# A change to a kernel

A Trainium2 kernel in raw Bass. Each change is traced through the code before it is run; then its result is given, and at the end why.

## The inputs

From the reference program:

~~~python
D_MODEL = 1024
BATCH = 1
SEQ = 512
DEPTH = 2
DEC_BATCH = 8
DEC_SEQ = 1
PAST_LEN = 4096
PAGE_SIZE = 128
N_MIXERS = 2
N_ML = (DEPTH + 1) // 2
N_GD = DEPTH // 2
N_MEM = 256
D_FF = 2816
FFN_RES = 0.5
EPS = 1e-6
ML_HEADS = 4
ML_DV = D_MODEL // ML_HEADS
ML_DQK = ML_DV // 2
ML_CHUNK = 64
ML_PROJ = 2 * ML_HEADS * ML_DQK + 2 * D_MODEL + 2 * ML_HEADS
GD_HEADS = 8
GD_DK = 128
GD_DV = D_MODEL // GD_HEADS
GD_CONV = 4
GD_CHUNK = 64
GD_QKV = 2 * GD_HEADS * GD_DK + GD_HEADS * GD_DV
GD_PROJ = GD_QKV + GD_HEADS * GD_DV + 2 * GD_HEADS
XA_HEADS = 4
XA_DH = D_MODEL // XA_HEADS
kernel_name = 'hybrid_mlstm_gdn_macaron_memory_step'
~~~

The reference program's inputs, by name, type and shape:

~~~text
x_prompt: float32 [1, 512, 1024]
x_sample: float32 [8, 1, 1024]
mem_prompt: float32 [1, 256, 1024]
cache_mem_k: float32 [2, 8, 256, 4, 256]
cache_mem_v: float32 [2, 8, 256, 4, 256]
state_mlstm_C: float32 [1, 8, 4, 128, 256]
state_mlstm_n: float32 [1, 8, 4, 128]
state_mlstm_m: float32 [1, 8, 4]
state_gdn_S: float32 [1, 8, 8, 128, 128]
state_gdn_conv: float32 [1, 8, 3, 3072]
g_ffn1: float32 [2, 1024]
ffn1_w_gate: float32 [2, 1024, 2816]
ffn1_w_up: float32 [2, 1024, 2816]
ffn1_w_down: float32 [2, 2816, 1024]
g_mix: float32 [2, 1024]
ml_w_in: float32 [1, 1024, 3080]
ml_b_i: float32 [1, 4]
ml_b_f: float32 [1, 4]
ml_g_head: float32 [1, 1024]
ml_w_out: float32 [1, 1024, 1024]
gd_w_in: float32 [1, 1024, 4112]
gd_conv_w: float32 [1, 4, 3072]
gd_a_log: float32 [1, 8]
gd_dt_bias: float32 [1, 8]
gd_g_out: float32 [1, 128]
gd_w_out: float32 [1, 1024, 1024]
g_xattn: float32 [2, 1024]
g_mem: float32 [2, 1024]
xa_w_q: float32 [2, 1024, 1024]
xa_w_k: float32 [2, 1024, 1024]
xa_w_v: float32 [2, 1024, 1024]
xa_w_o: float32 [2, 1024, 1024]
g_ffn2: float32 [2, 1024]
ffn2_w_gate: float32 [2, 1024, 2816]
ffn2_w_up: float32 [2, 1024, 2816]
ffn2_w_down: float32 [2, 2816, 1024]
g_final: float32 [1024]
~~~

## The kernel

This version passes the check below. Parts that the changes do not touch are left out, as marked.

~~~python
from contextlib import ExitStack, contextmanager
import concourse.bass as bass
from concourse import mybir
ALU = mybir.AluOpType
ACT = mybir.ActivationFunctionType
AX = mybir.AxisListType
F32 = mybir.dt.float32
F32R = mybir.dt.float32r
BF16 = mybir.dt.bfloat16
P = 128
D = 1024
KC = D // P
# ... lines 13 to 21 left out
NMEM = 256
MT = NMEM // P
XH = 4
XD = D // XH
MLH = 4
MLQ = 512
GH = 8
EPS = 1e-6
TB = LP // P
BIG = 1e30
class Own:
    def __init__(self, eng, sem):
        self.eng, self.sem, self.base, self.k, self.i, self.per = eng, sem, 0, 0, None, 0
    def link(self, ins):
        self.k += 1
        ins.then_inc(self.sem, 1)
        n = self.base + self.k
        self.eng.wait_ge(self.sem, n if self.i is None else self.i * self.per + n)
    @contextmanager
    def loop(self, count, per):
        self.base, self.k, self.per = self.base + self.k, 0, per
# ... lines 43 to 46 left out
        self.base, self.k, self.i = self.base + count * per, 0, None
class Steps:
    def __init__(self, sem, names):
        self.sem, self.n, self.at = sem, len(names), {x: k + 1 for k, x in enumerate(names)}
        assert len(self.at) == self.n
        self.told = 0
    def done(self, ins, *name, r=0):
        assert self.told % self.n + 1 == self.at[name], (name, self.told)
        self.told += 1
        ins.then_inc(self.sem, 1)
    def wait(self, eng, *name, r=0):
        eng.wait_ge(self.sem, r * self.n + self.at[name])
def halves(ap):
    return ap.rearrange("p (a b) -> p a b", a=2)
def program(nc, a, o):
    with ExitStack() as ctx:
        def sb(name, shape, dt=F32):
            return ctx.enter_context(nc.sbuf_tensor(name, shape, dt))
        def sem(name):
            return ctx.enter_context(nc.semaphore(name))
        x = sb("x", [P, KC, T])
        base_xg = nc.sbuf_base
# ... lines 69 to 81 left out
        tmp = sb("tmp", [P, 3, T + 4])
        two = sb("two", [72, NS])
        two_r = sb("two_r", [40, NS], F32R)
        ident_r = sb("ident_r", [40, 40], F32R)
        ident = sb("ident", [P, P])
# ... lines 87 to 93 stand in the diff
        msq = sb("msq", [TG, NTG])
        rtok = sb("rtok", [TG, NTG])
        small = sb("small", [P, 16])
        gm_raw = sb("gm_raw", [P, KC, P])
        base_keep = nc.sbuf_base
        keep = sb("keep", [P, 952])
        base = nc.sbuf_base
# ... lines 101 to 104 left out
            def put(name, shape, dt=F32):
                n = 4
                for k in shape[1:]:
                    n *= k
                t = nc.alloc_sbuf_tensor_at(name, shape, dt, offset=at[0])
                at[0] += (n + 31) // 32 * 32
                assert at[0] <= start + room, (name, at[0] - start - room)
                return t
# ... lines 113 to 136 left out
        ACC = ctx.enter_context(nc.psum_tensor("ACC", [P, 4, 512], F32))
        M = ctx.enter_context(nc.psum_tensor("M", [P, 4, 512], F32))
# ... lines 139 to 205 left out
        def ffn(which, l, gain_after):
            g = a[f"ffn{which}_w_gate"][l].rearrange("(k p) (n c) -> n p k c", p=P, c=P)
            u = a[f"ffn{which}_w_up"][l].rearrange("(k p) (n c) -> n p k c", p=P, c=P)
            dn = a[f"ffn{which}_w_down"][l].rearrange("(h k p) (n c) -> n h p k c", p=P, c=P, h=2)
# ... lines 210 to 260 left out
        put = placed(base, room)
        xin = put("xin", [P, TB, D])
# ... lines 263 to 269 stand in the diff
        put = placed(rest, room - 24 * T * 4)
# ... lines 271 to 278 left out
        put = placed(rest, 16384 + 8192)
# ... lines 280 to 292 left out
        put = placed(base, room)
# ... lines 294 to 313 left out
        put = placed(base_xg, XG)
# ... lines 315 to 317 left out
        put = placed(base, room)
        gp = put("gp", [P, 32, T])
        rest_g = base + 32 * T * 4
        put = placed(rest_g, room - 32 * T * 4)
# ... lines 322 to 325 left out
        put = placed(rest_g, 4 * GH * P * 4)
        la_r, lg_r, sp_r, lb_r, lt_r = [put(n, [GH, T]) for n in ("la_r", "lg_r", "sp_r", "lb_r", "lt_r")]
        put = placed(rest_g, room - 32 * T * 4)
        NT = [put(f"NT{c}", [P, GH, P]) for c in range(TB)]
# ... lines 330 to 333 left out
        XTs = nc.alloc_sbuf_tensor_at("XTs", [P, GH, P], F32, offset=at_yg)
# ... lines 335 to 342 left out
        Xs = nc.alloc_sbuf_tensor_at("Xs", [P, GH, P], F32, offset=base_sq)
# ... lines 344 to 348 left out
        scr_w = nc.dram_tensor("scr_w", (TB, GH, 4, 32, 32), F32).ap()
        scr_x = nc.dram_tensor("scr_x", (TB, GH, 4, 32, 32), F32).ap()
        def D_of(c, g):
            if c == 0:
# ... lines 353 to 361 stand in the diff
        put = placed(base, 16 * T * 4)
# ... lines 363 to 422 left out
        def pe_phase(pe, ph, before={}, mid={}, low={}, second=None, at={}):
# ... lines 424 to 464 left out
        def sp_phase(sp, ph, first=True, others=True, after={}):
            def unit(i, j):
# ... lines 467 to 471 left out
                sp.dma_start(raw[:, j, 0:ph.kn * P].rearrange("p (k c) -> p k c", c=P), ph.src(i, j)).then_inc(w_in[j], 16)
# ... lines 473 to 485 left out
        def act_split(act, ph, i, j, d):
# ... lines 487 to 491 left out
            act.activation(w_hi[:, j % 2, 0:n], raw[:, (j + d) % 4, 0:n], ACT.Copy).then_inc(w_hi_done, 1)
# ... lines 493 to 498 left out
        def split_next(split, eng, ph, j):
# ... lines 500 to 503 left out
            if split is act_split:
                eng.wait_ge(w_in[j - 2], 16 * (u // 4 + 1))
                eng.wait_ge(mm_done, u - 1)
                eng.activation(w_hi[:, s, 0:n], raw[:, j - 2, 0:n], ACT.Copy).then_inc(w_hi_done, 1)
# ... lines 508 to 511 left out
        def act_chunk(act, c, res, gain, ready):
            ready()
            to = fg if gain == "g_final" else xg_hi
            act.activation(to[:, c, :], x[:, c, :], ACT.Copy, scale=gcol(gain, c)).then_inc(xg_hi_done, 1)
# ... lines 516 to 549 left out
        def act_phase(act, ph, after={}, first_write=None, first={}):
# ... lines 551 to 578 left out
        def act_memkv(act, ph, u):
            to = kT if ph.n0 == 0 else vT
# ... lines 581 to 597 left out
        def dve_phase(dve, own, ph, after={}, first={}):
# ... lines 599 to 629 left out
            def unit_step(i, j, last):
# ... lines 631 to 664 left out
                elif ph.kind in ("proj", "projz"):
                    to = {"proj": pm, "projz": gp}[ph.kind]
# ... lines 667 to 711 left out
        def steps(name, names):
            return Steps(sem(name), [n if isinstance(n, tuple) else (n,) for n in names])
# ... lines 714 to 720 left out
        su_pool = steps("su_pool", ["ident", "gm", "const"])
# ... lines 722 to 749 left out
        def loads_of_setup():
            f = [(xin_s[:], a["x_sample"][:, 0, :])]
            at = 0
            for name in ("g_ffn1", "g_mix", "g_xattn", "g_mem", "g_ffn2", "g_final", "ml_g_head"):
                n = KC * (1 if name == "g_final" else a[name].shape[0])
                src = a[name].rearrange("(c p) -> c p", p=P) if name == "g_final" else a[name].rearrange("l (c p) -> (l c) p", p=P)
# ... lines 756 to 768 left out
        def act_loads(act):
            for n, (dst, src) in enumerate(SETUP):
                act.dma_start(dst, src).then_inc(vec_done if n < NVEC else ins_done, 16)
# ... lines 772 to 777 left out
        def pe_setup(pe):
# ... lines 779 to 783 left out
            su_pool.wait(pe, "ident")
# ... lines 785 to 794 left out
        def pe_conv(pe):
            su_pool.wait(pe, "const")
# ... lines 797 to 802 left out
        def dve_setup(dve, own):
# ... lines 804 to 829 left out
            su_pool.wait(dve, "const")
            dve.tensor_copy(two_r[:], two[0:40, :])
            own.link(dve.tensor_copy(ident_r[:], ident[0:40, 0:40]))
        def act_setup(act):
# ... lines 834 to 843 left out
            for c in range(KC):
                act.activation(xg_hi[:, c, :], x[:, c, :], ACT.Copy, scale=gcol("g_ffn1:0", c)).then_inc(xg_hi_done, 1)
# ... lines 846 to 852 left out
        def first_split_act(act, u):
            act.wait_ge(w_in[u], 16)
            act.activation(w_hi[:, u, 0:KC * P], raw[:, u, 0:KC * P], ACT.Copy).then_inc(w_hi_done, 1)
        def first_split_dve(dve, u):
            dve.wait_ge(w_hi_done, u + 1)
# ... lines 858 to 865 stand in the diff
            own.link(pool.memset(mhalf[:], -0.5))
# ... lines 867 to 886 stand in the diff
            ORDER, FIRST, LAST = "1245637", "125637", "1456372"
            SLOT = {"1": 0, "5": 1, "6": 2, "7": 3, "2": 4, "3": 5}
            PAIRS = {"12": slice(0, 5, 4), "57": slice(1, 4, 2), "63": slice(2, 6, 3)}
# ... lines 890 to 1030 left out
            def high(self, act, ph, u, group):
# ... lines 1032 to 1049 left out
                act.activation(self.part(u, group, 0), self.source(u, group), ACT.Copy).then_inc(q_high, 1)
# ... lines 1051 to 1094 left out
            def pe_plain(self, pe, ph, first):
# ... lines 1096 to 1101 left out
                def ready(k):
                    pe.wait_ge(xg_ready, KC * r + k + 1)
# ... lines 1104 to 1170 left out
            def dve_plain(self, dve, own, ph, first):
# ... lines 1172 to 1175 left out
                def up(n):
# ... lines 1177 to 1257 left out
            def down_high(self, act, ph, j):
                dn = ph.next
# ... lines 1260 to 1262 left out
            def down_low(self, dve, ph, j):
                dn = ph.next
# ... lines 1265 to 1321 left out
            def to(self, u, t):
# ... lines 1323 to 1440 left out
                at_dve.done(dve.tensor_scalar(macc, macc, 1.0 / D, EPS, ALU.mult, ALU.add), "ms")
# ... lines 1442 to 1462 left out
        def pe_kv_natural(pe, l, n):
            src = kT if n < 2 else vT
# ... lines 1465 to 1473 left out
            to = natural(n)
# ... lines 1475 to 1504 left out
        def pe_queries(pe, l, phs):
# ... lines 1506 to 1510 left out
            def spread(b):
                if b == 0:
                    at_dve.wait(pe, "q8", r=l)
                if b >= 2:
                    at_dve.wait(pe, "sc", b - 2, r=l)
                for d in range(2):
                    mm = pe.matmul(M[:, 2 * (b % 2) + d, :], two_r[:, b:b + 1].to_broadcast([40, P]),
                                   q40[:, d * 512:(d + 1) * 512], start=True, stop=True)
                at_pe.done(mm, "qb", b)
# ... lines 1520 to 1537 left out
        def pe_attn(pe, l, phs):
            def scores(h):
                if h > 0:
                    at_act.wait(pe, "e", h - 1, r=l)
                for b in range(TB):
                    to, t = M[:, b // 2, (b % 2) * NMEM:(b % 2 + 1) * NMEM], slice(b * P, (b + 1) * P)
# ... lines 1544 to 1548 left out
            def values(b):
# ... lines 1550 to 1553 left out
                for h in range(XH):
                    to, c = ACC[0:NS, 2 + h // 2, (h % 2) * XD:(h % 2 + 1) * XD], slice(h * XD, (h + 1) * XD)
# ... lines 1556 to 1598 left out
        st4 = tmp[:, 0, 0:4]
# ... lines 1600 to 1634 left out
        def dve_scores(dve, own, l):
# ... lines 1636 to 1660 left out
            def spaced():
                at_pe.wait(dve, "pT8", r=l)
                own.link(dve.memset(pd[:], 0.0))
                for m in range(MT):
                    src = ACC[:, 3, m * 32:(m + 1) * 32].rearrange("p (b h) -> p h b", h=XH)
# ... lines 1666 to 1736 left out
        class MLstm:
# ... lines 1738 to 1913 left out
            def spread(self, pe, h):
                ml_pool.wait(pe, "rt", h)
                for b in range(TB):
                    r = self.by_head(self.rt, h)[:, b:b + 1]
                    mm = pe.matmul(M[:, 2, b * P:(b + 1) * P], r.to_broadcast([P, P]), ident[:], start=True, stop=True)
                ml_pe.done(mm, "rb", h)
# ... lines 1920 to 2060 left out
            def dve_hooks(self, dve, own):
# ... lines 2062 to 2103 left out
                def masked(h):
                    dve.wait_ge(ml_mb[h], 16)
                    if h > 0:
                        ml_act.wait(dve, "W", h - 1)
                    ml_dve.done(dve.tensor_tensor(ml_Dg, ml_Mb[h].rearrange("p (b t) -> p b t", b=TB),
                                                  causal[:].unsqueeze(1).to_broadcast([P, TB, P]), ALU.add), "dg", h)
# ... lines 2110 to 2172 left out
                ml_dve.done(dve.scalar_tensor_tensor(n, M[:, 3, 4:8], 1.0 / 256, n, ALU.mult, ALU.add), "ms", h)
# ... lines 2174 to 2246 left out
            def pool(self, pool, own):
# ... lines 2248 to 2250 left out
                def roots(h):
                    ml_dve.wait(pool, "ms", h)
# ... lines 2253 to 2286 left out
        def act_gates(act, hi, n):
            act.wait_ge(g_in, 32 * (n + 1))
            act.activation(hi[:], gm_raw[:], ACT.Copy).then_inc(g_hi, 1)
        def dve_gates(dve, hi, lo, n):
            dve.wait_ge(g_hi, n + 1)
            dve.tensor_tensor(lo[:], gm_raw[:], hi[:].bitcast(F32), ALU.subtract).then_inc(g_split, 1)
# ... lines 2293 to 2312 stand in the diff
        gd_act = steps("gd_act", [("sq", q) for q in range(6)] + ["lg"] + [("sq", q) for q in (6, 7)] + ["rse"]
# ... lines 2314 to 2341 stand in the diff
        gd_wsx = sem("gd_wsx")
        gd_xs = sem("gd_xs")
        gd_ps = sem("gd_ps")
        gd_ld = sem("gd_ld")
        gd_st = sem("gd_st")
        gd_cv = sem("gd_cv")
# ... lines 2348 to 2350 left out
        class Gdn:
            g8 = slice(0, GH)
# ... lines 2353 to 2386 left out
            def sp_blocks(self, sp):
                def diagonal_blocks(c):
                    gd_dve.wait(sp, "nt", c)
                    for b in range(4):
                        r = slice(32 * b, 32 * b + 32)
                        sp.dma_start(scr_n[c, :, b].rearrange("h i j -> i h j"), NT[c][r, :, r]).then_inc(gd_nst, 16)
# ... lines 2393 to 2398 left out
            def sp(self, sp):
                gd_dve.wait(sp, "W")
                sp.dma_start(scr_w.rearrange("c h b i j -> (c h b) i j"), W[:]).then_inc(gd_wst, 16)
                gd_dve.wait(sp, "WT")
# ... lines 2403 to 2417 stand in the diff
                def load(h):
# ... lines 2419 to 2439 stand in the diff
                for h in range(4, GH):
# ... lines 2441 to 2530 left out
            def pe(self, pe):
                A = lambda g: ACC[:, 2 * g, :]
                B = lambda g: ACC[:, 2 * g + 1, :]
                C = lambda g: M[:, 2 * g, :]
                E = lambda g: M[:, 2 * g + 1, :]
                ts = lambda c: slice(c * P, (c + 1) * P)
                def each(name, c, out, lhs, rhs, ready=lambda g: None):
                    for g in G2:
                        ready(g)
                        gd_pe.done(self.heads(g, lambda h, q: pe.matmul(out(g)[:, q], lhs(h), rhs(h), start=True, stop=True)), name, c, g)
                def turned(name, c, out, first, ready):
                    for g in G2:
                        ready(g)
                        gd_pe.done(self.heads(g, lambda h, q: pe.transpose(out(g)[:, q], gp[:, first + h, ts(c)], ident[:])), name, c, g)
# ... lines 2545 to 2555 stand in the diff
                            gd_act.wait(pe, "cv", 0)
                        b = 2 * (n % 2)
# ... lines 2558 to 2585 stand in the diff
                    src = uu if c > 0 else vNc
                    each("u", c, B, lambda h: XTb[c % 2][:, h, :], lambda h: src[:, h, :], ready)
                def out(c):
                    gd_pool.wait(pe, "qe", c)
                    for g in G2:
                        gd_act.wait(pe, "uu", c, g)
# ... lines 2592 to 2596 left out
                def ds(c):
# ... lines 2598 to 2604 left out
                def norms(c):
                    r = lambda h: self.rs[:, c * GH + h:c * GH + h + 1].to_broadcast([P, P])
                    each("fb", c, B, r, lambda h: ident[:], lambda g: gd_dve.wait(pe, "fr", c))
                def state_keys(h, of, at):
                    pe.wait_ge(gd_sS[h], 16)
                    for b in range(NS):
                        mm = pe.matmul(of[:, at + 2 * b:at + 2 * b + 2], self.state_seen(h)[:, b, :],
                                       gp[:, h:h + GH + 1:GH, LP + b:LP + b + 1].rearrange("p a o -> p (a o)"),
                                       start=True, stop=True)
                    gd_pe.done(mm, "sk", h)
                def turned_updates(q):
                    gd_dve.wait(pe, "u8", q)
# ... lines 2617 to 2626 left out
                x5(0)
                xt5(0)
                y6(0)
                xt6(0)
                for c in range(TB - 1):
# ... lines 2632 to 2638 stand in the diff
                    u(c)
                    keys(n)
                    y5(n)
                    out(c)
                    ds(c)
                    x5(n)
                    xt5(n)
                    sums(c)
                    y6(n)
# ... lines 2648 to 2664 stand in the diff
                state_keys(7, ACC[:, 2], 48)
# ... lines 2666 to 2672 stand in the diff
                gd_dve.wait(pe, "y", TB - 1)
# ... lines 2674 to 2688 left out
            def act_prepare(self, act, own):
# ... lines 2690 to 2712 left out
                def exps(c):
                    for gr in G2:
                        gd_dve.wait(act, "dg", c, gr)
                    if c > 0:
                        gd_pool.wait(act, "qe", c - 1)
# ... lines 2718 to 2729 left out
                def sample_rows():
                    gd_pe.wait(act, "k8")
                    gd_pool.wait(act, "kz")
# ... lines 2733 to 2745 left out
            def act(self, act, own):
# ... lines 2747 to 2759 left out
                def copies(name, of, n, to, bank, **more):
                    for g in G2:
                        gd_pe.wait(act, of, n, g)
# ... lines 2763 to 2768 stand in the diff
                    gd_act.done(act.activation(gy_hi[:, :, ts(c)], gp[:, 24:32, ts(c)], ACT.Copy), "yh", c)
                def conv_rows():
                    for n in range(3):
                        gd_pe.wait(act, "cv", n)
# ... lines 2773 to 2775 left out
                def conv_stores():
                    for n in range(3):
                        gd_act.wait(act, "cv", n)
# ... lines 2779 to 2786 left out
                def root(c):
                    gd_dve.wait(act, "ms", c)
# ... lines 2789 to 2791 left out
                gd_act.wait(act, "kd")
# ... lines 2793 to 2800 stand in the diff
                        values(n)
                    if c == 0:
                        act.wait_ge(gd_cv, 16 * 6)
                    copies("uu", "u", c, lambda g: uu[:, hs(g)], lambda g: ACC[:, 2 * g + 1, :], scale=1.0 if c == 0 else -1.0)
# ... lines 2805 to 2813 stand in the diff
                                    "fsq", c, g)
                    if c == TB - 1:
# ... lines 2816 to 2824 stand in the diff
                gd_act.done(act.activation(self.gs8.rearrange("p (h b) -> p h b", b=NS), gp[:, 16:24, LP:T], ACT.Square), "sq8")
# ... lines 2826 to 2829 left out
                gd_dve.wait(act, "ul", 1)
                self.spread(act, 0)
            def spread(self, act, n):
                h = UPDATES[2 * n]
                if n >= 2:
                    gd_pe.wait(act, "out", UPDATES[2 * n - 3])
                for b in range(NS):
                    ins = act.activation(Ud[:, n % 2, b, :], u72[:, h * P:(h + 2) * P].bitcast(F32), ACT.Copy, scale=two[:, b:b + 1])
                gd_act.done(ins, "Ud", n)
# ... lines 2839 to 2843 left out
            def dve_prepare(self, dve, own):
# ... lines 2845 to 2924 left out
                def unit():
                    gd_pool.wait(dve, "w0")
# ... lines 2927 to 2939 left out
                def turned():
                    gd_dve.wait(dve, "W")
                    gd_dve.done(dve.tensor_copy(blk[:], W[:].rearrange("p i j -> p j i")), "WT")
# ... lines 2943 to 2985 left out
            def dve(self, dve, own):
                hs = lambda g: slice(4 * g, 4 * g + 4)
                ts = lambda c: slice(c * P, (c + 1) * P)
                gain = cols[:, 96:97]
                C = lambda g: self.four(M[:, 2 * g, :])
                E = lambda g: self.four(M[:, 2 * g + 1, :])
                def keys(n):
                    for g in G2:
# ... lines 2994 to 3010 stand in the diff
                        gd_pe.wait(dve, "o", c, g)
                        A = (ACC if c < TB - 1 else M)[:, 2 * g, :]
                        if c == 0:
                            ins = dve.tensor_copy(gm_raw[:, hs(g)], self.four(A))
# ... lines 3015 to 3021 left out
                def rest(c):
                    for g in G2:
                        gd_pe.wait(dve, "ks", c, g)
# ... lines 3025 to 3030 left out
                def means(c):
                    gd_pe.wait(dve, "fs", c)
# ... lines 3033 to 3039 left out
                def normed(c):
                    gd_pool.wait(dve, "oz", c)
                    for g in G2:
                        gd_pe.wait(dve, "fb", c, g)
# ... lines 3044 to 3046 left out
                def seen(h, bank):
                    gd_pe.wait(dve, "sk", h)
                    gd_dve.done(dve.tensor_copy(self.gs8[:, 16 * h:16 * h + 16], M[:, bank, 0:16]), "skc", h)
                def sample(q):
                    if q == 0:
                        gd_dve.wait(dve, "skc", 3)
                    else:
                        gd_pe.wait(dve, "sk", 7)
# ... lines 3055 to 3063 left out
                    gd_dve.done(dve.tensor_tensor(v, v, t, ALU.add), "u8", q)
                gd_act.wait(dve, "kd")
# ... lines 3066 to 3070 left out
                for c in range(TB - 1):
                    n = c + 1
                    for g in G2:
                        gd_pe.wait(dve, "ds", c, g)
# ... lines 3075 to 3085 left out
                    if (n, 0) in EARLY:
                        seen(EARLY[n, 0], 1)
                c = TB - 1
                def updates_low(q):
                    gd_act.wait(dve, "u8", q)
                    at = slice(512 * q, 512 * q + 512)
# ... lines 3092 to 3097 stand in the diff
                updates_low(0)
                sample(1)
# ... lines 3100 to 3110 left out
                own.link(dve.tensor_copy(gy_hi[:, :, LP:T], y))
                gd_dve.done(dve.tensor_tensor(gy_lo[:, :, LP:T], y, gy_hi[:, :, LP:T].bitcast(F32), ALU.subtract), "y8")
# ... lines 3113 to 3122 stand in the diff
                    gd_act.wait(pool, "y", c)
                    for g in G2:
                        gd_pe.wait(pool, "qk", c, g)
                    gd_pool.done(pool.tensor_tensor(gp[:, 0:GH, t], gp[:, 0:GH, t], Yg[:], ALU.mult), "qe", c)
                gd_pool.wait(pool, "qe", TB - 1)
# ... lines 3128 to 3131 left out
                gd_pool.done(pool.memset(w[:, 0:1024:33], 1.0), "w0")
                gd_dve.wait(pool, "cs8")
                gd_pool.done(pool.tensor_tensor(k72[:], zeros72(D), zeros72(D), ALU.mult), "kz")
# ... lines 3135 to 3149 stand in the diff
                        gd_act.wait(pool, "o", c, g)
                    t = slice(c * P, (c + 1) * P)
                    gd_pool.done(pool.tensor_tensor(gp[:, 24:32, t], gp[:, 16:24, t], gp[:, 24:32, t], ALU.mult), "oz", c)
                def low(c):
                    gd_act.wait(pool, "yh", c)
# ... lines 3155 to 3169 stand in the diff
        fi_pe = steps("fi_pe", [("t", 0), ("t", 1), ("t", 2), ("t", 3), ("t", TB)])
        fi_act = steps("fi_act", [("y", 1), ("y", 3)])
        fi_dve = steps("fi_dve", [("y", 0), ("y", 2), ("y", TB)])
        put = placed(base, room)
# ... lines 3174 to 3180 left out
        def pe_final(pe):
            def turned(b, c):
                n = fi_size(b)
                return pe.transpose(fi_bank(b)[0:n, c // 4, (c % 4) * P:(c % 4 + 1) * P], fg[:, c, b * P:b * P + n], ident[:])
# ... lines 3185 to 3272 left out
        def _(sp):
# ... lines 3274 to 3305 left out
        def _(pe):
# ... lines 3307 to 3341 left out
        def _(act):
# ... lines 3343 to 3381 left out
        def _(dve):
# ... lines 3383 to 3419 left out
        def _(pool):
# ... lines 3421 to 3462 left out
    for name, shape, _ in _OUTS:
# ... lines 3464 to 3467 left out
~~~

## The check

Each version is built for the chip and then run in the instruction-level simulator with its race detector on. The run must end, and the outputs must be finite and agree with the reference within bounds. A version can fail by a data race, a semaphore race, a deadlock, NaN or inf, wrong values, a read of memory that it has not written, or a refusal by the build. The simulator fills memory that was never written with NaN and refuses most reads of bytes that still belong to an earlier tile.

## Change 1, to the kernel above

~~~diff
--- before.py
+++ after.py
@@ -87,7 +87,6 @@
         ones = sb("ones", [P, P])
         pick = sb("pick", [P, 80])
         causal = sb("causal", [P, P], BF16)
-        level = sb("level", [P, 2, P], BF16)
         mhalf = sb("mhalf", [P, 128])
         cols = sb("cols", [P, 97])
         convw = sb("convw", [P, 96])
@@ -263,7 +262,7 @@
         xin_s = put("xin_s", [NS, D])
         vec_in = put("vec_in", [97, P])
         conv_in = put("conv_in", [96, P])
-        masks = put("masks", [P, 3, P])
+        masks = put("masks", [P, P])
         put = placed(base, room)
         pm = put("pm", [P, 24, T])
         rest = base + 24 * T * 4
@@ -353,9 +352,10 @@
                 return gm_raw[:, 4 * g:4 * g + 4, :]
             return tails[:, 4 * g:4 * g + 4, KC * P + (c - 1) * P:KC * P + c * P]
         put = placed(base_xg, XG)
-        X5, Yb, rr5, rr6, XT0, XT1, vNc, uu = [put(n, [P, GH, P]) for n in
-                                               ("X5", "Yb", "rr5", "rr6", "XT0", "XT1", "vNc", "uu")]
-        XTb = [XT0, XT1]
+        X1, Yb, _, _, XT1, _, vNc, uu = [put(n, [P, GH, P]) for n in ("X1", "Yb", "st6", "st4", "XT1", "cvr", "vNc", "uu")]
+        Y5 = nc.alloc_sbuf_tensor_at("Y5", [P, GH, 32], F32, offset=base_xg + 4096)
+        Y6 = nc.alloc_sbuf_tensor_at("Y6", [P, GH, 64], F32, offset=base_xg + 5120)
+        Xb, XTb = [Xs, X1], [XTs, XT1]
         cvo = [nc.alloc_sbuf_tensor_at("cvA", [11, 1024], F32, offset=base_R),
                nc.alloc_sbuf_tensor_at("cvB", [11, 1024], F32, offset=base_xg + 28 * 1024),
                nc.alloc_sbuf_tensor_at("cvC", [11, 1024], F32, offset=base_xg + 20 * 1024)]
@@ -858,8 +858,8 @@
             dve.tensor_tensor(w_lo[:, u, 0:KC * P], raw[:, u, 0:KC * P], w_hi[:, u, 0:KC * P].bitcast(F32),
                               ALU.subtract).then_inc(w_split, 1)
         def pool_setup(pool, own):
-            own.link(pool.memset(masks[:, 2, :], 0.0))
-            su_pool.done(pool.affine_select(out=ident[:], in_=masks[:, 2, :], compare_op=ALU.not_equal, fill=1.0, base=0,
+            own.link(pool.memset(masks[:], 0.0))
+            su_pool.done(pool.affine_select(out=ident[:], in_=masks[:], compare_op=ALU.not_equal, fill=1.0, base=0,
                                             pattern=[[-1, P]], channel_multiplier=1), "ident")
             su_pool.done(pool.memset(gm_raw[:], 0.0), "gm")
             own.link(pool.memset(ones[:], 1.0))
@@ -867,20 +867,8 @@
             own.link(pool.memset(pick[:], 0.0))
             own.link(pool.memset(pick[:, 39:40], 1.0))
             su_pool.wait(pool, "gm")
-            own.link(pool.affine_select(out=causal[:], in_=masks[:, 2, :], compare_op=ALU.is_ge, fill=BIG, base=0,
+            own.link(pool.affine_select(out=causal[:], in_=masks[:], compare_op=ALU.is_ge, fill=BIG, base=0,
                                         pattern=[[1, P]], channel_multiplier=-1))
-            for l in range(3):
-                cur = masks[:, l, :]
-                own.link(pool.memset(cur, 1.0))
-                if l < 2:
-                    B = 32 << l
-                    v = cur.rearrange("p (n b) -> p n b", b=B)
-                    own.link(pool.affine_select(out=v, in_=v, compare_op=ALU.is_ge, fill=0.0, base=0,
-                                                pattern=[[-B, P // B], [0, B]], channel_multiplier=1))
-                    own.link(pool.affine_select(out=v, in_=v, compare_op=ALU.is_ge, fill=0.0, base=B - 1,
-                                                pattern=[[B, P // B], [0, B]], channel_multiplier=-1))
-                if l > 0:
-                    own.link(pool.tensor_tensor(level[:, l - 1, :], cur, masks[:, l - 1, :], ALU.subtract))
             own.link(pool.tensor_tensor(two[:], ident[0:72, 0:NS], ident[0:72, 32:40], ALU.add))
             su_pool.done(pool.tensor_tensor(two[:], two[:], ident[0:72, 64:72], ALU.add), "const")
         class Quads:
@@ -2293,20 +2281,20 @@
         MLX = MLstm()
         G2 = range(2)
         UPDATES = list(range(GH))
-        EARLY = {(0, 1): 0, (1, 1): 1, (2, 0): 2, (2, 1): 3}
+        EARLY = {(0, 1): 0, (1, 1): 1, (2, 0): 2}
         gd_pe = steps("gd_pe", ["cs", ("sq", 0), ("sq", 1), "gates"] + [("sq", q) for q in range(2, 8)] + ["small"]
                       + [("sq", q) for q in range(8, 12)] + [("gb", 0, 0), ("gb", 0, 1), ("kk", 0, 0), ("sq", 12), ("sq", 13),
                                                              ("kk", 0, 1), ("sq", 14), ("sq", 15), ("qk", 0, 0), ("qk", 0, 1)]
                       + [(s, c, g) for c in range(1, TB) for s in ("gb", "kk", "qk") for g in G2] + ["n8", "qk8", "k8"]
                       + [("cv", n) for n in range(3)] + [(s, 0, g) for s in ("v", "kt") for g in G2]
-                      + [(s, 0, g) for s in ("y5", "x5", "xt5", "y6", "xt6") for g in G2]
+                      + [("y5", 0, 0), ("y5", 0, 1), ("x5", 0), ("xt5", 0, 0), ("xt5", 0, 1), ("y6", 0), ("xt6", 0)]
                       + [x for c in range(TB - 1) for x in
                          [("v", c + 1, g) for g in G2] + ([("sk", EARLY[c, 0])] if (c, 0) in EARLY else [])
-                         + [(s, c if s in ("u", "o", "ds") else c + 1, g) for s in ("u", "kt", "y5", "o", "ds", "x5", "xt5")
-                            for g in G2] + [("fs", c)] + [(s, c + 1, g) for s in ("y6", "ks") for g in G2]
-                         + [("fb", c, g) for g in G2] + ([("sk", EARLY[c, 1])] if (c, 1) in EARLY else [])
-                         + [("xt6", c + 1, g) for g in G2]]
-                      + [("u", TB - 1, g) for g in G2] + [("sk", 4)] + [("o", TB - 1, g) for g in G2] + [("sk", 5)]
+                         + [(s, c if s in ("u", "o", "ds") else c + 1, g) for s in ("u", "kt", "y5", "o", "ds") for g in G2]
+                         + [("x5", c + 1), ("xt5", c + 1, 0), ("xt5", c + 1, 1), ("fs", c), ("y6", c + 1)]
+                         + [("ks", c + 1, g) for g in G2] + [("fb", c, g) for g in G2]
+                         + ([("sk", EARLY[c, 1])] if (c, 1) in EARLY else []) + [("xt6", c + 1)]]
+                      + [("u", TB - 1, g) for g in G2] + [("sk", 3), ("sk", 4)] + [("o", TB - 1, g) for g in G2] + [("sk", 5)]
                       + [("ds", TB - 1, g) for g in G2] + [("uT", 0), ("sk", 6), ("fs", TB - 1), ("sk", 7)]
                       + [("fb", TB - 1, g) for g in G2] + ["fs8", ("uT", 1)]
                       + [("out", h) for h in UPDATES])
@@ -2314,28 +2302,28 @@
                        + [("sq", q) for q in range(8, 10)] + ["lnk"] + [("sq", q) for q in range(10, 13)] + ["kd"]
                        + [("y", 0), ("dt", 0, 0), ("dt", 0, 1)] + [("sq", q) for q in range(13, 16)]
                        + [x for c in range(1, TB) for x in [("y", c), ("dt", c, 0), ("dt", c, 1)]] + ["cs8", "s8", "p8", "k8"]
-                       + ["z"] + [("cv", n) for n in range(3)] + [("v", 0)] + [(s, 0, g) for s in ("Y5", "Y6") for g in G2]
+                       + ["z"] + [("cv", n) for n in range(3)] + [("v", 0)] + [("Y5", 0, 0), ("Y5", 0, 1), ("Y6", 0)]
                        + [x for c in range(TB) for x in ([("v", c + 1)] if c < TB - 1 else []) + [("uu", c, g) for g in G2]
                           + ([("yh", c - 1)] if 0 < c < TB - 1 else [])
                           + ([("Y5", c + 1, g) for g in G2] if c < TB - 1 else []) + [("o", c, g) for g in G2]
                           + [("fsq", c, g) for g in G2] + ([("yh", c - 1)] if c == TB - 1 else []) + [("sr", c)]
-                          + ([("Y6", c + 1, g) for g in G2] if c < TB - 1 else [])]
+                          + ([("Y6", c + 1)] if c < TB - 1 else [])]
                        + [("u8", 0), "sq8", ("yh", TB - 1), "fr8", ("u8", 1)] + [("Ud", n) for n in range(4)])
         gd_dve = steps("gd_dve", ["cst", "graw", "rows", "kn", "small", "gt", ("dg", 0, 0), ("dg", 0, 1), "ntg", ("nt", 0), "qn", ("qk", 0)]
                        + [x for c in range(1, TB) for x in [("dg", c, 0), ("dg", c, 1), ("nt", c), ("qk", c)]]
                        + ["cs8", "n8", "q8", "qk8", "qkS", "W", "WT", "kl"]
-                       + [(s, 0, g) for s in ("kd", "X5", "XT5", "XT6") for g in G2]
+                       + [("kd", 0, g) for g in G2] + [("X5", 0), ("XT5", 0, 0), ("XT5", 0, 1), ("XT6", 0)]
                        + [x for c in range(TB - 1) for x in
-                          [(s, c if s == "s" else c + 1, g) for s in ("kd", "s", "X5", "XT5") for g in G2] + [("ms", c), ("fr", c)]
+                          [(s, c if s == "s" else c + 1, g) for s in ("kd", "s") for g in G2]
+                          + [("X5", c + 1), ("XT5", c + 1, 0), ("XT5", c + 1, 1), ("ms", c), ("fr", c)]
                           + [("r", c + 1, g) for g in G2] + [("n", c, g) for g in G2]
                           + ([("skc", EARLY[c, 1])] if (c, 1) in EARLY else [])
-                          + [("XT6", c + 1, g) for g in G2] + ([("skc", EARLY[c + 1, 0])] if (c + 1, 0) in EARLY else [])]
-                       + [("u8", 0), ("ms", TB - 1), ("fr", TB - 1), ("ul", 0), ("u8", 1)]
+                          + [("XT6", c + 1)] + ([("skc", EARLY[c + 1, 0])] if (c + 1, 0) in EARLY else [])]
+                       + [("skc", 3), ("u8", 0), ("ms", TB - 1), ("fr", TB - 1), ("ul", 0), ("u8", 1)]
                        + [("n", TB - 1, g) for g in G2] + ["ms8", ("y", TB - 1), "y8", ("ul", 1), ("s", TB - 1, 0), ("s", TB - 1, 1)]
                        + [("S8", h) for h in UPDATES])
-        gd_pool = steps("gd_pool", [("qe", c) for c in range(TB)] + ["zt", "w0", "kz", "zx", ("r5", 0), ("r6", 0), ("r5", 1), ("r6", 1)]
-                        + [x for c in range(TB) for x in ([("r5", c + 2)] if c + 2 < TB else []) + [("oz", c)]
-                           + ([("r6", c + 2)] if c + 2 < TB else []) + ([("y", c - 1)] if c > 0 else [])])
+        gd_pool = steps("gd_pool", [("qe", c) for c in range(TB)] + ["zt", "w0", "kz", "zx", "zx1", "zt1"]
+                        + [x for c in range(TB) for x in [("oz", c)] + ([("y", c - 1)] if c > 0 else [])])
         gd_nst = sem("gd_nst")
         gd_blk = sem("gd_blk")
         gd_wst = sem("gd_wst")
@@ -2403,15 +2391,19 @@
                 sp.dma_start(scr_x.rearrange("c h b i j -> (c h b) i j"), blk[:]).then_inc(gd_wsx, 16)
                 sp.dma_start(o["s_conv"][:, 0:2, :], a["state_gdn_conv"][0][:, 1:3, :]).then_inc(gd_st, 16)
                 def spread(c):
-                    if c > 0:
-                        gd_dve.wait(sp, "XT5", c - 1, 1)
-                    for to, src in ((XTs, scr_w), (Xs, scr_x)):
+                    for to, src in ((XTb[c % 2], scr_w), (Xb[c % 2], scr_x)):
                         if c == 0 and to is XTs:
                             gd_pool.wait(sp, "zt")
                             sp.wait_ge(gd_wst, 16)
                         elif c == 0:
                             sp.wait_ge(gd_wsx, 16)
                             gd_pool.wait(sp, "zx")
+                        elif c == 1:
+                            gd_pool.wait(sp, "zt1")
+                        elif to is XTb[c % 2]:
+                            gd_pe.wait(sp, "u", c - 2, 1)
+                        else:
+                            gd_pe.wait(sp, "y6", c - 2)
                         for b in range(4):
                             r = slice(32 * b, 32 * b + 32)
                             sp.dma_start(to[r, :, r], src[c, :, b].rearrange("h i j -> i h j")).then_inc(gd_xs, 16)
@@ -2419,21 +2411,20 @@
                     sp.dma_start(self.state_seen(h), self.state_in(h)).then_inc(gd_sS[h], 16)
                 spread(0)
                 spread(1)
-                gd_pool.wait(sp, "r6", 1)
+                gd_pe.wait(sp, "y6", 0)
                 load(0)
+                spread(2)
+                gd_pe.wait(sp, "y6", 1)
                 load(1)
-                spread(2)
-                gd_pool.wait(sp, "r6", 2)
+                spread(3)
+                gd_pe.wait(sp, "y6", 2)
                 load(2)
-                spread(3)
-                gd_pool.wait(sp, "r6", 3)
+                load(4)
+                gd_pe.wait(sp, "y6", TB - 1)
                 load(3)
-                gd_pe.wait(sp, "y5", TB - 1, 1)
-                load(4)
-                gd_pe.wait(sp, "y6", TB - 1, 1)
                 load(5)
                 load(6)
-                gd_pe.wait(sp, "xt6", TB - 1, 1)
+                gd_pe.wait(sp, "xt6", TB - 1)
                 load(7)
                 gd_pool.wait(sp, "y", TB - 2)
                 gd_dve.wait(sp, "y8")
@@ -2545,11 +2536,11 @@
                 def values(n):
                     if (n - 2, 1) in EARLY:
                         gd_dve.wait(pe, "skc", EARLY[n - 2, 1])
-                    turned("v", n, C, 16, lambda g: gd_act.wait(pe, "Y6", n - 1, g) if n > 0 else None)
+                    turned("v", n, C, 16, lambda g: gd_act.wait(pe, "Y6", n - 1) if n > 0 else None)
                 def keys(n):
                     if (n - 1, 0) in EARLY:
                         gd_dve.wait(pe, "skc", EARLY[n - 1, 0])
-                    turned("kt", n, E, GH, lambda g: gd_dve.wait(pe, "XT6", n - 1, g) if n > 0 else None)
+                    turned("kt", n, E, GH, lambda g: gd_dve.wait(pe, "XT6", n - 1) if n > 0 else None)
                 def conv_rows():
                     for n in range(3):
                         if n == 2:
@@ -2558,28 +2549,52 @@
                         for k in range(KC):
                             mm = pe.transpose(ACC[0:11, b + k // 4, (k % 4) * P:(k % 4 + 1) * P], xs[:, KC * n + k, :], ident[:])
                         gd_pe.done(mm, "cv", n)
+                def corner(b):
+                    return slice(64 * b, 64 * b + 32), slice(64 * b + 32, 64 * b + 64)
+                h32 = lambda h: slice(32 * h, 32 * h + 32)
+                h64 = lambda h: slice(64 * h, 64 * h + 64)
+                up, dn = slice(0, 64), slice(64, P)
                 def y5(n):
+                    gd_dve.wait(pe, "nt", n)
                     gd_act.wait(pe, "v", n)
-                    gd_pool.wait(pe, "r5", n)
                     pe.wait_ge(gd_xs, 16 * 8 * (n + 1))
-                    each("y5", n, C, lambda h: rr5[:, h, :], lambda h: Xs[:, h, :])
+                    for h in range(GH):
+                        for b in G2:
+                            f, l = corner(b)
+                            mm = pe.matmul(M[l, 2 * b, h32(h)], NT[n][f, h, l], Xb[n % 2][f, h, f], start=True, stop=True)
+                            if h == GH - 1:
+                                gd_pe.done(mm, "y5", n, b)
                 def x5(n):
-                    each("x5", n, C, lambda h: XTs[:, h, :], lambda h: Yb[:, h, :], lambda g: gd_act.wait(pe, "Y5", n, g))
+                    gd_act.wait(pe, "Y5", n, 0)
+                    f, l = corner(0)
+                    for h in range(GH):
+                        mm = pe.matmul(M[l, 0, h32(h)], XTb[n % 2][l, h, l], Y5[l, h, :], start=True, stop=True)
+                    gd_pe.done(mm, "x5", n)
                 def xt5(n):
-                    each("xt5", n, E, lambda h: Yb[:, h, :], lambda h: XTs[:, h, :], lambda g: gd_dve.wait(pe, "kd", n, g))
+                    gd_act.wait(pe, "Y5", n, 1)
+                    gd_dve.wait(pe, "kd", n, 1)
+                    for h in range(GH):
+                        for b in G2:
+                            f, l = corner(b)
+                            mm = pe.matmul(M[f, 2 * b + 1, h32(h)], Y5[l, h, :], XTb[n % 2][l, h, l], start=True, stop=True)
+                            if h == GH - 1:
+                                gd_pe.done(mm, "xt5", n, b)
                 def y6(n):
-                    gd_pool.wait(pe, "r6", n)
-                    each("y6", n, C, lambda h: rr6[:, h, :], lambda h: X5[:, h, :], lambda g: gd_dve.wait(pe, "X5", n, g))
+                    gd_dve.wait(pe, "X5", n)
+                    for h in range(GH):
+                        mm = pe.matmul(M[dn, 0, h64(h)], NT[n][up, h, dn], Xb[n % 2][up, h, up], start=True, stop=True)
+                    gd_pe.done(mm, "y6", n)
                 def xt6(n):
-                    def ready(g):
-                        gd_act.wait(pe, "Y6", n, g)
-                        gd_dve.wait(pe, "XT5", n, g)
-                    each("xt6", n, E, lambda h: Yb[:, h, :], lambda h: XTb[n % 2][:, h, :], ready)
+                    gd_act.wait(pe, "Y6", n)
+                    gd_dve.wait(pe, "XT5", n, 1)
+                    for h in range(GH):
+                        mm = pe.matmul(M[up, 1, h64(h)], Y6[dn, h, :], XTb[n % 2][dn, h, dn], start=True, stop=True)
+                    gd_pe.done(mm, "xt6", n)
                 def ks(c):
                     each("ks", c, A, lambda h: gp[:, GH + h, ts(c)], lambda h: gm_raw[:, h, :], lambda g: gd_dve.wait(pe, "s", c - 1, g))
                 def u(c):
                     def ready(g):
-                        gd_dve.wait(pe, "XT6", c, g)
+                        gd_dve.wait(pe, "XT6", c)
                         if c > 0:
                             gd_dve.wait(pe, "r", c, g)
                             gd_dve.wait(pe, "n", c - 1, g)
@@ -2632,7 +2647,7 @@
                     n = c + 1
                     values(n)
                     if (c, 0) in EARLY:
-                        gd_dve.wait(pe, "XT6", c, 0)
+                        gd_dve.wait(pe, "XT6", c)
                         state_keys(EARLY[c, 0], M[:, 1], 0)
                     if c == 0:
                         gd_act.wait(pe, "cv", 2)
@@ -2648,17 +2663,17 @@
                     ks(n)
                     norms(c)
                     if (c, 1) in EARLY:
-                        gd_act.wait(pe, "Y6", n, 0)
+                        gd_act.wait(pe, "Y6", n)
                         state_keys(EARLY[c, 1], M[:, 0], 0)
                     xt6(n)
                 c = TB - 1
                 u(c)
-                gd_act.wait(pe, "Y6", c, 1)
+                state_keys(3, M[:, 1], 0)
+                gd_act.wait(pe, "Y6", c)
                 state_keys(4, ACC[:, 2], 0)
                 out(c)
                 state_keys(5, ACC[:, 2], 16)
                 ds(c)
-                gd_dve.wait(pe, "XT6", c, 0)
                 turned_updates(0)
                 state_keys(6, ACC[:, 2], 32)
                 sums(c)
@@ -2666,7 +2681,6 @@
                 norms(c)
                 gd_act.wait(pe, "sq8")
                 gd_pe.done(pe.matmul(ACC[:, 2, 64:128], ones[:], self.gs8, start=True, stop=True), "fs8")
-                gd_dve.wait(pe, "XT6", c, 1)
                 turned_updates(1)
                 gd_pool.wait(pe, "y", c - 1)
             def second_half(self, pe):
@@ -2763,6 +2777,14 @@
                         gd_act.done(act.activation(to(g), self.four(bank(g)), ACT.Copy, **more), name, n, g)
                 hs = lambda g: slice(4 * g, 4 * g + 4)
                 ts = lambda c: slice(c * P, (c + 1) * P)
+                def fifth(n):
+                    for b in G2:
+                        l = slice(64 * b + 32, 64 * b + 64)
+                        gd_pe.wait(act, "y5", n, b)
+                        gd_act.done(act.activation(Y5[l], M[l, 2 * b, 0:256].rearrange("p (h t) -> p h t", h=GH), ACT.Copy), "Y5", n, b)
+                def sixth(n):
+                    gd_pe.wait(act, "y6", n)
+                    gd_act.done(act.activation(Y6[64:P], M[64:P, 0, :].rearrange("p (h t) -> p h t", h=GH), ACT.Copy), "Y6", n)
                 def high(c):
                     for g in G2:
                         gd_dve.wait(act, "n", c, g)
@@ -2793,8 +2815,8 @@
                 conv_rows()
                 values(0)
                 conv_stores()
-                copies("Y5", "y5", 0, lambda g: Yb[:, hs(g)], lambda g: M[:, 2 * g, :])
-                copies("Y6", "y6", 0, lambda g: Yb[:, hs(g)], lambda g: M[:, 2 * g, :])
+                fifth(0)
+                sixth(0)
                 for c in range(TB):
                     n = c + 1
                     if n < TB:
@@ -2805,9 +2827,7 @@
                     if 0 < c < TB - 1:
                         high(c - 1)
                     if n < TB:
-                        for g in G2:
-                            gd_pe.wait(act, "xt6", c, g)
-                        copies("Y5", "y5", n, lambda g: Yb[:, hs(g)], lambda g: M[:, 2 * g, :])
+                        fifth(n)
                     copies("o", "o", c, lambda g: gp[:, 16 + 4 * g:20 + 4 * g, ts(c)], lambda g: ACC[:, 2 * g + 1, :])
                     for g in G2:
                         gd_act.done(act.activation(gp[:, 4 * g:4 * g + 4, ts(c)], self.four(ACC[:, 2 * g + 1, :]), ACT.Square),
@@ -2816,9 +2836,7 @@
                         high(c - 1)
                     root(c)
                     if n < TB:
-                        for g in G2:
-                            gd_pe.wait(act, "xt5", n, g)
-                        copies("Y6", "y6", n, lambda g: Yb[:, hs(g)], lambda g: M[:, 2 * g, :])
+                        sixth(n)
                 updates(0)
                 for q in G2:
                     gd_dve.wait(act, "u8", q)
@@ -2994,17 +3012,19 @@
                         gd_pe.wait(dve, "kt", n, g)
                         gd_dve.done(dve.tensor_tensor(kdec[:, hs(g)], E(g), self.per(self.kdS, n, g), ALU.mult), "kd", n, g)
                 def fifth(n):
-                    for g in G2:
-                        gd_pe.wait(dve, "x5", n, g)
-                        gd_dve.done(dve.tensor_tensor(X5[:, hs(g)], Xs[:, hs(g)], C(g), ALU.subtract), "X5", n, g)
-                    for g in G2:
-                        gd_pe.wait(dve, "xt5", n, g)
-                        gd_dve.done(dve.tensor_tensor(XTb[n % 2][:, hs(g)], XTs[:, hs(g)], E(g), ALU.subtract), "XT5", n, g)
+                    gd_pe.wait(dve, "x5", n)
+                    gd_dve.done(dve.tensor_scalar(Xb[n % 2][32:64, :, 0:32], M[32:64, 0, 0:256].rearrange("p (h t) -> p h t", h=GH),
+                                                  -1.0, None, ALU.mult), "X5", n)
+                    for b in G2:
+                        f = slice(64 * b, 64 * b + 32)
+                        gd_pe.wait(dve, "xt5", n, b)
+                        gd_dve.done(dve.tensor_scalar(XTb[n % 2][f, :, 64 * b + 32:64 * b + 64],
+                                                      M[f, 2 * b + 1, 0:256].rearrange("p (h t) -> p h t", h=GH),
+                                                      -1.0, None, ALU.mult), "XT5", n, b)
                 def sixth(n):
-                    for g in G2:
-                        gd_pe.wait(dve, "xt6", n, g)
-                        t = XTb[n % 2][:, hs(g)]
-                        gd_dve.done(dve.tensor_tensor(t, t, E(g), ALU.subtract), "XT6", n, g)
+                    gd_pe.wait(dve, "xt6", n)
+                    gd_dve.done(dve.tensor_scalar(XTb[n % 2][0:64, :, 64:P], M[0:64, 1, :].rearrange("p (h t) -> p h t", h=GH),
+                                                  -1.0, None, ALU.mult), "XT6", n)
                 def state(c):
                     for g in G2:
                         gd_pe.wait(dve, "ds", c, g)
@@ -3092,6 +3112,7 @@
                     gd_dve.done(dve.tensor_tensor(u72[32:32 + NS, at], M[0:NS, 1 + 2 * q, :], u72[0:NS, at].bitcast(F32),
                                                   ALU.subtract), "ul", q)
                 own.link(dve.tensor_copy(u72[:], zeros72(D)))
+                seen(3, 1)
                 sample(0)
                 means(c)
                 roots(c)
@@ -3113,10 +3134,6 @@
                 updates_low(1)
                 state(c)
             def pool(self, pool, own):
-                def masked(to, n, level_of):
-                    pool.tensor_tensor(to[:, 0:4], NT[n][:, 0:4], level[:, level_of].unsqueeze(1).to_broadcast([P, 4, P]), ALU.mult)
-                    return pool.tensor_tensor(to[:, 4:8], NT[n][:, 4:8], level[:, level_of].unsqueeze(1).to_broadcast([P, 4, P]),
-                                              ALU.mult)
                 gd_act.wait(pool, "sq", 15)
                 for c in range(TB):
                     t = slice(c * P, (c + 1) * P)
@@ -3135,15 +3152,8 @@
                 pool.wait_ge(gd_wsx, 16)
                 gd_pool.done(pool.memset(Xs[:], 0.0), "zx")
                 pool.wait_ge(acc_free, GD_Z.t0 + GD_Z.units)
-                def fifth(n):
-                    gd_dve.wait(pool, "nt", n)
-                    if n > 0:
-                        gd_pe.wait(pool, "y5", n - 1, 1)
-                    gd_pool.done(masked(rr5, n, 0), "r5", n)
-                def sixth(n):
-                    if n > 0:
-                        gd_pe.wait(pool, "y6", n - 1, 1)
-                    gd_pool.done(masked(rr6, n, 1), "r6", n)
+                gd_pool.done(pool.memset(X1[:], 0.0), "zx1")
+                gd_pool.done(pool.memset(XT1[:], 0.0), "zt1")
                 def gated(c):
                     gd_act.wait(pool, "z")
                     for g in G2:
@@ -3155,15 +3165,8 @@
                     t = slice(c * P, (c + 1) * P)
                     gd_pool.done(pool.tensor_tensor(gy_lo[:, :, t], gp[:, 24:32, t], gy_hi[:, :, t].bitcast(F32), ALU.subtract),
                                  "y", c)
-                for n in range(2):
-                    fifth(n)
-                    sixth(n)
                 for c in range(TB):
-                    if c + 2 < TB:
-                        fifth(c + 2)
                     gated(c)
-                    if c + 2 < TB:
-                        sixth(c + 2)
                     if c > 0:
                         low(c - 1)
         GDX = Gdn()
~~~

### Trace

1. The diff, hunk by hunk.
- `level` is removed. `masks` shrinks to [P, P], and `pool_setup` loses the mask loop.
- XG slots of 4096 B: X1 at 0, Y5 at 4096, Y6 at 5120, XT1 at 16 KiB, cvr at 20 KiB, vNc, uu. `Xb = [Xs, X1]`, `XTb = [XTs, XT1]`.
- EARLY loses (2,1). The lists of `gd_pe`, `gd_act`, `gd_dve` and `gd_pool` are rewritten.
- SP: the waits in `spread(c)` and the places of `load(h)` change.
- PE: y5, x5, xt5, y6 and xt6 work on 32- and 64-wide blocks in M banks 0 to 3.
- ACT: `fifth` and `sixth` copy blocks into Y5 and Y6.
- DVE: negated blocks go into Xb and XTb; `seen(3, 1)` is added.
- Pool: the masked products go; X1 and XT1 are zeroed under "zx1" and "zt1".

2. Space. [P, 8, 128] fp32 is 4096 B per partition, so eight slots fill 32 KiB. Y5 takes 8*32*4 = 1024 B (4096 to 5120). Y6 takes 8*64*4 = 2048 B (5120 to 7168), inside slot 1. cvC at 20 KiB is slot 5, now without an XT tenant, and cvB at 28 KiB is uu as before. XT1 at 16 KiB meets neither.

3. Are the PE operands legal? y5, b=1: lhsT is NT[64:96, h, 96:128], rhs is Xb[64:96, h, 64:96], output is M[96:128, 2]. K is 32 at row 64 and the column tile is 96. xt5, b=1: row 96, output partitions 64:96, bank 3. y6: K=64 at row 0, output 64:128, 8*64 = 512 columns, one bank. xt6: K=64 at row 64, output 0:64. The two row tiles used alternately in y5 go to banks 0 and 2, and in xt5 to banks 1 and 3, so different row tiles do not write one bank together.

4. Algebra. y5 gives N21·X11. x5 uses lhsT = XT22, so X22·Y5, negated into X[32:64, 0:32]. xt5 gives Y5ᵀ·XT22, which goes into XT[f, l]. y6 gives N(dn,up)·X(up,up), and xt6 gives Y6ᵀ·XT(dn,dn). On reuse at n=2, the stale corners [f, l] and [up, dn] are not read before XT5 and XT6 rewrite them. The zero blocks come from "zx", "zt", "zx1" and "zt1". The values hold.

5. PSUM reuse, bank 0 at n: v(n) is read before y5 (`gd_act.wait(pe, "v", n)`). y5's b=0 part is read by Y5(n,0) before x5, x5 by X5(n) before y6, and y6 by Y6(n) before values(n+1). Bank 2: Y5(n,1) is earlier on ACT than Y6(n), whose count values(n+1) awaits. Banks 1 and 3: kd(n,1) is awaited before xt5. xt6 awaits XT5(n,1) before overwriting bank 1. Each turn is ordered by a count.

6. Lists. PE loop calls: v, sk(c,0), u, kt, y5 x2, o, ds, x5, xt5 x2, fs, y6, ks, fb, sk(c,1), xt6; the list has this order. Tail: u, sk3, sk4, o, sk5, ds, uT0, sk6, fs, sk7, fb, fs8, uT1; equal. On DVE, skc 3 precedes u8 0, as `seen(3, 1)` precedes `sample(0)`. Some of the DVE loop body is left out. Pool: "zx", "zx1", "zt1", then oz and y; equal.

7. sk3 into bank 1. u(3) has awaited XT6(3), so the bank is free, and uT0 awaits u8 0, which follows skc 3 on DVE. The removed XT6 waits before `turned_updates` are therefore covered.

8. Loads. The body of `state_seen` is left out. Placing load(0) to load(3) after y6(0) to y6(3) fits buffers over NT[0..3], whose last reads are those y6 calls. The slots of 4 to 7 cannot be settled from the printed lines.

9. Could SP block? spread(2) awaits u(0,1) and y6(0), both before y5(2) on PE. spread(3) awaits u(1,1) and y6(1), both before y5(3). load(0) follows y6(0), and sk0 comes after y6(1). load(2) follows y6(2), and sk2 comes in trip c=2. No cycle appears.

10. Do the spreads stay apart on `gd_xs`? Each spread issues 2*4 = 8 DMAs of +16, that is 128. y5(n) waits `pe.wait_ge(gd_xs, 16 * 8 * (n + 1))`: 128, 256, 384, 512. The removed lines were `if c > 0: gd_dve.wait(sp, "XT5", c - 1, 1)`. XT5(c-1) follows xt5(c-1), hence y5(c-1) and its wait. So before the change no DMA of spread(c) could start until the wait for 128*c had been met.

11. Now SP runs `spread(0)` and `spread(1)` in succession. For c == 1 the only wait is `gd_pool.wait(sp, "zt1")`. Pool reaches "zt1" after "zx", the `acc_free` wait and two memsets. Nothing there depends on y5(0), nor on gd_xs having reached 128, and SP never awaits gd_xs in between.

12. The increments by hand. With 16 DMAs able to be in flight, y5(0)'s threshold of 128 can be met by the eight of spread(0), or by part of them plus early increments of spread(1). Does the shared SP queue order them? The Trainium skill's DMA page says completion is not FIFO per issuing engine, and that two in-flight DMAs sharing a semaphore can satisfy the earlier wait with the later one's increments. Each block DMA covers 32 partitions spread over engines that finish independently. The queue does not close this.

13. Same question at spread(2). It awaits u(0,1), then y6(0). On PE, u(0) comes before keys(1) and y5(1), and y6(0) is earlier still. So spread(2) can issue before y5(1)'s wait for 256 is met, while spread(1) may still be in flight. spread(3) awaits u(1,1), which comes before y5(2) and its 384. The fault repeats at every trip.

14. Consequence beyond the count: y5(0) could read Xs, and later x5 XTs, before the last blocks of spread(0) land, since this count is their only guard. That is the data side of the same fault; the ambiguous wait is the direct one.

15. Weighing. Arithmetic, PSUM turns, operand shapes and step orders hold where printed. The fault is the shared `gd_xs`: spread(1) is unordered with the wait for 128 in y5(0), and later spreads repeat it. The structure exists on every schedule, and the race detector should report a wait that different increments can meet. The forecast is a semaphore race. What remains is the chance that the detector treats DMAs of one queue as ordered.

Verdict before the run: it fails with a semaphore race (chance of passing: 10 in 100).

### Result

The version failed with a semaphore race.

~~~text
SemaphoreRace: PE (I-11184) waits for semaphore $194 gd_xs >= 128, which can be met by SP (I-952) (incremented it to 16), SP (I-953) (incremented it to 32), SP (I-954) (incremented it to 48), SP (I-955) (incremented it to 64), SP (I-958) (incremented it to 80), SP (I-959) (incremented it to 96), SP (I-960) (incremented it to 112), SP (I-961) (incremented it to 128) and also by SP (I-959) (incremented it to 96), SP (I-960) (incremented it to 112), SP (I-961) (incremented it to 128), SP (I-963) (incremented it to 144), SP (I-964) (incremented it to 160), SP (I-965) (incremented it to 176), SP (I-966) (incremented it to 192), SP (I-968) (incremented it to 208): on hardware the wait may pass after either.
~~~

## Trying a fix

Steps 10 to 13 found it: the eight increments counted by y5(0)'s `gd_xs >= 128` are I-952 to I-961, and I-963 to I-968 of spread(1) can fill in. SP must meet 128*c before spread(c); that wait covers every spread without changing any total.

~~~diff
--- before.py
+++ after.py
@@ -2392,4 +2392,6 @@
                 sp.dma_start(o["s_conv"][:, 0:2, :], a["state_gdn_conv"][0][:, 1:3, :]).then_inc(gd_st, 16)
                 def spread(c):
+                    if c > 0:
+                        sp.wait_ge(gd_xs, 16 * 8 * c)
                     for to, src in ((XTb[c % 2], scr_w), (Xb[c % 2], scr_x)):
                         if c == 0 and to is XTs:
~~~

Every increment of spread(c) now follows the 128*c increments that y5(c-1) counts, so 128, 256 and 384 each have one set of producers, and the blocks have landed. SP waits only on its own earlier DMAs, so no cycle arises, and the final count stays 512. No memory or step count changes. The risk left is a second fault behind the first, chiefly in the left-out state buffers or the guards of the Pool memsets of X1 and XT1. Chance of passing: 82 in 100.

The patched version passed the check.

The run confirms the cure in the simulator; the patched version was not run on a chip. Each later spread now starts after the blocks before it have landed, so the patch orders the DMAs themselves. It gives up the overlap of one spread with the next and keeps the rest of the change. "SP must meet 128*c" is too strong: ordering a later spread after the wait in `y5(c - 1)` is also safe.

## Why change 1 failed

The deciding rule is from the Trainium skill's DMA page: completion is not FIFO per issuing engine, and DMAs in flight on one semaphore can fill an earlier wait. Before the change, `gd_dve.wait(sp, "XT5", c - 1, 1)` held `spread(c)` until `y5(c - 1)` had passed its wait.

A chip would be harmed: `y5(0)` could read blocks that have not landed, and the page reports stale reads on trn2 from this arithmetic.

The trace in hindsight. The forecast before the first run was right. Steps 10 to 12 decided it and hold.

Step 13 is false where it says "The fault repeats at every trip". The waits for 128, 256 and 384 have a later spread able to fill them; `y5(3)`, in the last trip, waits for 512, the total of four spreads, so it needs every increment. The failing run stopped at 128, so the cases at 256 and 384 were not shown by a run, though the code supports them.

The patched version settles the doubts about step orders, PSUM turns and the SP waits in the simulator. Step 8 rested on left-out lines: the body of `state_seen` and the slots of loads 4 to 7.

To carry over. When a change replaces the wait that held back a later batch of DMAs, check that the later batch still follows either the consumer's wait on the earlier batch or that batch's own increments, if both increment one semaphore. Issue order on the SP queue does not keep the counts apart.
